# Adaptive-norm trunk block with sparse attention, gMLP, mLSTM and an MLP

A Trainium2 kernel in Tile, and a series of changes to it. Each change is traced through the code, then its result is given.

The kernel normalises and modulates 512 tokens of width 1024, then runs an attention branch, a gMLP branch and an mLSTM branch, merges them through gates, and closes with a 4096-wide MLP and a final norm. Most large products use an F32R high part and a low part made by `split` or `chunk`, so `mm3` issues three matmuls per step into one PSUM bank. The PSUM pool has the tags `mm`, `S`, `acc` and `T` with two banks each, while weights stream through `raw`, `hi` and `lo` slots and long-lived pages rotate through the `h`, `yc`, `kv` and `mr` tags. Tile orders the engines by tracking reads and writes of tiles, and `tc.manual_schedule` fixes the written order on the named engines in the early projection and in the attention loop. There the generators `fill` and `cmp1` are advanced between the calls of `scores`, `exps`, `scale`, `turn` and `apply`.

## The inputs

The reference program's inputs, by name, type and shape:

~~~text
x: float32 [1, 512, 1024]
c: float32 [1, 1024]
g_norm1: float32 [1, 1024]
g_norm2: float32 [1, 1024]
w_ada: float32 [1, 1024, 6144]
b_ada: float32 [1, 6144]
w_in: float32 [1, 1024, 7456]
gm_ln_g: float32 [1, 512]
gm_ln_b: float32 [1, 512]
gm_ws: float32 [1, 4, 128, 128]
gm_bs: float32 [1, 4, 128]
ml_conv_w: float32 [1, 4, 1024]
ml_conv_b: float32 [1, 1024]
ml_gate_b: float32 [1, 8]
ml_norm_g: float32 [1, 512]
nsa_pe_k: float32 [1, 32, 64]
nsa_pe_v: float32 [1, 32, 64]
nsa_phi_k1: float32 [1, 2048, 64]
nsa_phi_k2: float32 [1, 64, 64]
nsa_phi_v1: float32 [1, 2048, 64]
nsa_phi_v2: float32 [1, 64, 64]
w_up_a: float32 [1, 512, 1024]
w_up_b: float32 [1, 512, 1024]
w_up_c: float32 [1, 512, 1024]
w_out: float32 [1, 1024, 1024]
w_mlp1: float32 [1, 1024, 4096]
w_mlp2: float32 [1, 4096, 1024]
g_final: float32 [1024]
~~~

## The kernel

This version passes the check below. Parts that the changes do not touch are left out, as marked.

~~~python
from contextlib import ExitStack
import concourse.bass as bass
import concourse.tile as tile
from concourse import mybir
from concourse.masks import make_identity
from concourse._compat import with_exitstack
F32 = mybir.dt.float32
F32R = mybir.dt.float32r
AF = mybir.ActivationFunctionType
ALU = mybir.AluOpType
AX = mybir.AxisListType
P = 128
S = 512
D = 1024
KD = D // P
NT = S // P
FF = 4096
NF = FF // P
EPS = 1e-6
NEG = -1e33
GELU_C = 0.7978845608028654
GELU_A = 0.044715
ML_SCALE = 128.0 ** -0.5
FILL_AT = (2, 3, 3, 4)
DVE_HI = True
SB_BUFS = 3
PRE_FILL = 16
SPLIT_SB = (0,1)
SLOPES = [2.0 ** (-(h + 1)) for h in range(8)]
V_C, V_G1, V_G2, V_SH1, V_SC1, V_SH2, V_SC2, V_CB, V_CW, V_PEK, V_PEV, V_LNG, V_LNB, V_NG, V_N = (
    0, 8, 16, 24, 32, 40, 48, 56, 64, 96, 128, 160, 164, 168, 172)
R_GB, R_BS = 0, 8
ZT_NKC, ZT_NVC, ZT_GU, ZT_MQK, ZT_SIG = 0, 1, 2, 6, 14
def boff(tb):
    return tb * (tb + 1) // 2 * P
def doff(sb):
    return [0, 512, 896, 1152][sb]
@with_exitstack
def trunk_kernel(ctx: ExitStack, tc: tile.TileContext, x, vecs, rows, late_rows, ada1, w_ada,
                 w_early, w_zt, w_tok, w_small, phi1, phi2, ws_t, w_up, w_out, w_m1, w_m2, out):
    nc = tc.nc
    V, A, G, T = nc.vector, nc.scalar, nc.gpsimd, nc.tensor
    const = ctx.enter_context(tc.tile_pool(name="const", bufs=1))
    stream = ctx.enter_context(tc.tile_pool(name="stream", bufs=2))
    small = ctx.enter_context(tc.tile_pool(name="small", bufs=2))
    psum = ctx.enter_context(tc.tile_pool(name="psum", bufs=2, space=bass.MemoryType.PSUM))
    work = ctx.enter_context(tc.tile_pool(name="work", bufs=1))
    nsa_scope, first_scope, win_scope, gm_scope, ml_scope = [ExitStack() for _ in range(5)]
    nsa = nsa_scope.enter_context(tc.tile_pool(name="nsa", bufs=1, reuse_waits="tile"))
    first = first_scope.enter_context(tc.tile_pool(name="first", bufs=1, reuse_waits="tile"))
    SLOTS = {"h": 16, "yc": 8, "kv": 20, "mr": 8}
    def page(tag, name, dt=F32, width=S):
        t = work.tile([P, 520 if tag == "kv" else S], dt, name=name, tag=tag, bufs=SLOTS[tag])
        return t[:, :width]
    def temp(pool, name, tag, bufs, dt=F32, width=S):
        return pool.tile([P, width], dt, name=name, tag=tag, bufs=bufs)
    def bank(tag, name):
        return psum.tile([P, 512], F32, name=name, tag=tag)
    def f(ap):
        return ap.bitcast(F32)
    def split(hi, lo, src, scale=None):
        if scale is None:
            A.copy(hi, src)
            V.tensor_tensor(lo, src, f(hi), op=ALU.subtract)
        else:
            A.activation(hi, src, AF.Copy, scale=scale)
            V.scalar_tensor_tensor(lo, src, scale, f(hi), op0=ALU.mult, op1=ALU.subtract)
    def load(src, cols):
        raw = stream.tile([P, D], F32, name="w_raw", tag="raw", bufs=3)
        nc.sync.dma_start(raw[:, :cols], src)
        return raw[:, :cols]
    def chunk(src, cols=D, pool_lo=False, dve_hi=False):
        raw = load(src, cols)
        hi = stream.tile([P, D], F32R, name="w_hi", tag="hi")[:, :cols]
        lo = stream.tile([P, D], F32R, name="w_lo", tag="lo")[:, :cols]
        V.tensor_copy(hi, raw) if dve_hi else A.copy(hi, raw)
        (G if pool_lo else V).tensor_tensor(lo, raw, f(hi), op=ALU.subtract)
        return hi, lo
    def mm3(ps, ah, al, bh, bl, first, last):
        T.matmul(ps, ah, bh, start=first, stop=False)
        T.matmul(ps, ah, bl, start=False, stop=False)
        T.matmul(ps, al, bh, start=False, stop=last)
    def rstd_of(ss, n, name, scale=1.0 / D):
        r = small.tile([P, n], F32, name=name)
        V.tensor_scalar(r, ss, scale, EPS, op0=ALU.mult, op1=ALU.add)
        G.tensor_tensor(r, r, mhalf[:, 0:r.shape[1]], op=ALU.pow)
        return r
    def tsl(tb):
        return slice(tb * P, (tb + 1) * P)
    vec = const.tile([P, V_N], F32, name="vec")
    nc.sync.dma_start(vec, vecs)
    xt = []
    for tb in range(NT):
        pr = []
        for hf in range(2):
            t = page("kv", "x_in")
            nc.sync.dma_start(t, x[tsl(tb), hf * 512:(hf + 1) * 512])
            pr.append(t)
        xt.append(pr)
    ident = const.tile([P, P], F32, name="ident")
    make_identity(nc, ident)
    mhalf = const.tile([P, 16], F32, name="mhalf")
    G.memset(mhalf, -0.5)
    ones = const.tile([P, P], F32, name="ones")
    V.memset(ones, 1.0)
    cond = const.tile([P, KD], F32, name="cond")
    cth = small.tile([P, KD], F32, name="cth")
    A.activation(cth, vec[:, V_C:V_C + 8], AF.Tanh, scale=0.5)
    V.scalar_tensor_tensor(cth, cth, 1.0, vec[:, V_C:V_C + 8], op0=ALU.add, op1=ALU.mult)
    V.tensor_scalar(cond, cth, 0.5, None, op0=ALU.mult)
    bsc1 = nsa.tile([P, 8], F32, name="bsc1")
    V.tensor_scalar(bsc1, vec[:, V_SC1:V_SC1 + 8], 1.0, None, op0=ALU.add)
    ss1 = small.tile([P, NT, 2], F32, name="ss1")
    xT = [first.tile([P, 4, S], F32, name=f"xT{hf}") for hf in range(2)]
    for tb in range(NT):
        for hf in range(2):
            xi = xt[tb][hf]
            tp = bank(("mm", "S", "acc")[(2 * tb + hf) % 3], "x_T")
            for q in range(4):
                T.transpose(tp[:, tsl(q)], xi[:, tsl(q)], ident)
            dst = xT[hf][:, :, tsl(tb)]
            src = tp.rearrange("p (q t) -> p q t", q=4)
            junk = temp(first, "junk", "ht", 3)
            if hf == 0:
                A.activation(junk, xi, AF.Square, accum_out=ss1[:, tb, 0:1])
                V.tensor_copy(dst, src)
            else:
                V.scalar_tensor_tensor(junk, xi, 1.0, xi, op0=ALU.mult, op1=ALU.mult, accum_out=ss1[:, tb, 1:2])
                A.copy(dst, src)
    ssum = small.tile([P, NT], F32, name="ssum")
    V.tensor_tensor(ssum, ss1[:, :, 0], ss1[:, :, 1], op=ALU.add)
    r1 = rstd_of(ssum, NT, "r1")
    rb = first.tile([P, S], F32, name="rb")
    dg = first.tile([P, S], F32, name="dg")
    for tb in range(NT):
        V.tensor_scalar(dg[:, tsl(tb)], ident, r1[:, tb:tb + 1], None, op0=ALU.mult)
    hh, hl = [], []
    early = [bank(t, "early") for t in ("mm", "mm", "S", "S", "acc", "acc")]
    accs_, ws_early = {}, {}
    def early_mod(j):
        raws = []
        for q in range(4):
            raw = temp(first, "ada_raw", "ada", 8)
            nc.sync.dma_start(raw, ada1[j][:, q * 512:(q + 1) * 512])
            raws += [raw[:, 0:256], raw[:, 256:512]]
        ws_early[j] = chunk(w_early[j], 768, pool_lo=True)
        if j == 0:
            accs_[j] = [(w, cond[:, k:k + 1]) for k, w in enumerate(raws)]
            return
        acc = temp(first, "ada_acc", "acc", 2, width=D)
        prod = [acc[:, i * 256:(i + 1) * 256] for i in (1, 2, 3)]
        acc = acc[:, 0:256]
        for k, w in enumerate(raws):
            if k in (3, 5, 7):
                A.activation(prod[(k - 3) // 2], w, AF.Copy, scale=cond[:, k:k + 1])
            elif k == 0:
                V.tensor_scalar(acc, w, cond[:, 0:1], None, op0=ALU.mult)
            else:
                V.scalar_tensor_tensor(acc, w, cond[:, k:k + 1], acc, op0=ALU.mult, op1=ALU.add)
        G.tensor_tensor(prod[0], prod[0], prod[1], op=ALU.add)
        G.tensor_tensor(prod[0], prod[0], prod[2], op=ALU.add)
        V.tensor_tensor(acc, acc, prod[0], op=ALU.add)
        accs_[j] = [(acc, ones[:, 0:1])]
    def early_h(j):
        tp = bank("T", "ada_T")
        ts_ = accs_.pop(j)
        for i, (a, c_) in enumerate(ts_):
            for u in range(2):
                T.matmul(tp[:, u:u + 1], a[:, u * P:(u + 1) * P], c_, start=i == 0 and u == 0,
                         stop=i == len(ts_) - 1 and u == 1)
        if j == 0:
            rp = bank("T", "r_T")
            T.matmul(rp, ones, dg, start=True, stop=True)
            A.copy(rb, rp)
        ab = small.tile([P, 2], F32, name="ab")
        V.tensor_scalar(ab[:, 0:1], tp[:, 1:2], bsc1[:, j:j + 1], vec[:, V_G1 + j:V_G1 + j + 1], op0=ALU.add,
                        op1=ALU.mult)
        V.tensor_scalar(ab[:, 1:2], tp[:, 0:1], vec[:, V_SH1 + j:V_SH1 + j + 1], None, op0=ALU.add)
        h, hi, lo = temp(first, "h_tmp", "ht", 3), page("h", "h_hi", F32R), page("h", "h_lo", F32R)
        V.scalar_tensor_tensor(h, xT[j // 4][:, j % 4, :], ab[:, 0:1], rb, op0=ALU.mult, op1=ALU.mult)
        A.activation(hi, h, AF.Identity, bias=ab[:, 1:2])
        V.scalar_tensor_tensor(lo, h, ab[:, 1:2], f(hi), op0=ALU.add, op1=ALU.subtract)
        hh.append(hi)
        hl.append(lo)
    with tc.manual_schedule(engines={mybir.EngineType.PE}):
        early_mod(0)
        early_h(0)
        for j in range(KD):
            wh, wl = ws_early.pop(j)
            if j + 1 < KD:
                early_mod(j + 1)
            for i in range(6):
                T.matmul(early[i], wh[:, tsl(i)], hh[j], start=j == 0, stop=False)
            if j + 1 < KD:
                early_h(j + 1)
            for i in range(6):
                T.matmul(early[i], wh[:, tsl(i)], hl[j], start=False, stop=False)
                T.matmul(early[i], wl[:, tsl(i)], hh[j], start=False, stop=j == KD - 1)
    master = nsa.tile([P, 512], F32, name="master")
    G.iota(master, pattern=[[1, 512]], base=-384, channel_multiplier=-1, allow_small_or_imprecise_dtypes=True)
    G.affine_select(out=master, in_=master, pattern=[[-1, 512]], compare_op=ALU.is_ge, fill=NEG, base=384,
                    channel_multiplier=1)
    cmaster = nsa.tile([P, NT, 32], F32, name="cmaster")
    G.iota(cmaster, pattern=[[-128, NT], [16, 32]], base=0, channel_multiplier=-1,
           allow_small_or_imprecise_dtypes=True)
    G.tensor_scalar(cmaster, cmaster, 15.5, None, op0=ALU.add)
    G.affine_select(out=cmaster, in_=cmaster, pattern=[[128, NT], [-16, 32]], compare_op=ALU.is_ge, fill=NEG,
                    base=-31, channel_multiplier=1)
    flag = const.tile([P, 1], F32, name="flag")
# ... lines 210 to 212 left out
    dmask = const.tile([P, P], F32, name="dmask")
# ... lines 214 to 216 left out
    p2 = nsa.tile([64, 192], F32, name="p2")
    nc.sync.dma_start(p2, phi2)
    gb = nsa.tile([P, 8], F32, name="gb")
    nc.sync.dma_start(gb, rows[R_GB:R_GB + 8].partition_broadcast(P))
    def zt(n, pool_lo=False, tag="mm"):
        wh, wl = chunk(w_zt[n], D, pool_lo)
        ps = bank(tag, "zt")
        for k in range(KD):
            mm3(ps, wh[:, tsl(k)], wl[:, tsl(k)], hh[k], hl[k], k == 0, k == KD - 1)
        return ps
    def ztok(n, evac, pool_lo=True):
        ps = [bank("mm", "ztok") for _ in range(2)]
        for c in range(2):
# ... lines 230 to 251 left out
    def evac_q(h):
        ps = early[h // 2]
        r = (h % 2) * 64
        o = 64 - r
        A.activation(Q2[h][r:r + 64, :], ps[r:r + 64, :], AF.Copy, scale=0.125)
        V.scalar_tensor_tensor(Q2[h][o:o + 64, :], ps[r:r + 64, :], 0.125, f(Q2[h][r:r + 64, :]), op0=ALU.mult,
                               op1=ALU.subtract)
    def evac_k(br, g):
        ps = early[4 + br]
        r = g * 64
        o = 64 - r
        A.copy(Khh[br, g][r:r + 64, :], ps[r:r + 64, :])
        A.copy(Khh[br, g][o:o + 64, :], ps[r:r + 64, :])
        V.tensor_tensor(Kll[br, g][r:r + 64, :], ps[r:r + 64, :], f(Khh[br, g][r:r + 64, :]), op=ALU.subtract)
        V.tensor_copy(Kll[br, g][o:o + 64, :], f(Kll[br, g][r:r + 64, :]))
# ... lines 267 to 272 left out
    kch = nsa.tile([P, 64], F32R, name="kch")
    kcl = nsa.tile([P, 64], F32R, name="kcl")
    wins = {}
    first_scope.close()
    cw = win_scope.enter_context(tc.tile_pool(name="cw", bufs=1, reuse_waits="tile"))
# ... lines 278 to 290 left out
    def halves(name, src, eng):
        t = temp(cw, name, name, 2, F32R, width=2 * D).rearrange("p (m s c) -> p m s c", m=16, s=2)
        A.copy(t[:, :, 0, :], src)
        eng.tensor_tensor(t[:, :, 1, :], src, f(t[:, :, 0, :]), op=ALU.subtract)
        return t
    phis = []
    def compress(n):
# ... lines 298 to 301 left out
        hs = small.tile([64, 64], F32, name="c_hid")
        t1 = small.tile([64, 64], F32, name="c_t1")
# ... lines 304 to 317 left out
        for g in range(2):
            hr = small.tile([64, 4, 32], F32, name="c_rep")
# ... lines 320 to 322 left out
            vv = nsa.tile([P, 128], F32R, name=f"vc{g}")
# ... lines 324 to 330 left out
    V32 = [nsa.tile([P, 2, 2, 128], F32, name=f"v32_{tb}") for tb in range(NT)]
    mg = const.tile([P, NT, 8], F32, name="mg")
    gate = const.tile([P, NT, 24], F32, name="gate")
# ... lines 334 to 355 left out
    def cmp_scores(g):
# ... lines 357 to 361 left out
        for r in range(4):
            for tb in range(NT):
                o = (tb * 4 + r) * 32
                q = Q2[g * 4 + r][:, tsl(tb)]
                T.matmul(sp[:, o:o + 32], q, kch[:, g * 32:(g + 1) * 32], start=True, stop=False)
                T.matmul(sp[:, o:o + 32], q, kcl[:, g * 32:(g + 1) * 32], start=False, stop=True)
        cs = cb
        V.tensor_tensor(cs, sp, cb, op=ALU.add)
        yield
        c3 = cs.rearrange("p (n c) -> p n c", c=32)
        cm = small.tile([P, 16], F32, name="cmx")
        V.tensor_reduce(cm, c3, axis=AX.X, op=ALU.max)
        V.tensor_tensor(c3, c3, cm.unsqueeze(2).to_broadcast([P, 16, 32]), op=ALU.subtract)
        yield
        A.activation(cs, cs, AF.Exp)
        yield
        V.tensor_reduce(cm, c3, axis=AX.X, op=ALU.add)
        V.reciprocal(cm, cm)
        cg = small.tile([P, 16], F32, name="cgate")
        V.tensor_tensor(cg.rearrange("p (t r) -> p t r", t=4), cm.rearrange("p (t r) -> p t r", t=4),
                        gv3[:, :, g * 4:(g + 1) * 4, 0], op=ALU.mult)
        V.tensor_tensor(c3, c3, cg.unsqueeze(2).to_broadcast([P, 16, 32]), op=ALU.mult)
        yield
        tp = bank("T", "cT")
        for tb in range(NT):
            T.transpose(tp[:, tsl(tb)], cs[:, tsl(tb)], ident)
        pch, pcl = temp(att, "pch", "pc", 4, F32R), temp(att, "pcl", "pc", 4, F32R)
        split(pch, pcl, tp)
        pc[g] = (pch, pcl)
        yield
    bias_of, accs, yraw, step_ = {}, {}, {}, {}
    def scores(n, tb):
        h, br = divmod(n, 2)
        if tb == 0:
# ... lines 396 to 398 left out
            mx = small.tile([P, NT], F32, name="mx", bufs=3)
            sums = small.tile([P, NT], F32, name="sums", bufs=3)
            step_[n] = (temp(att, "scores", "sb", SB_BUFS, width=1280), mx, sums)
        sb_, mx, _ = step_[n]
        n_ = (tb + 1) * P
        sp = bank("S", "S")
        q = Q2[h][:, tsl(tb)]
        T.matmul(sp[:, :n_], q, Khh[br, h // 4][:, :n_], start=True, stop=False)
        T.matmul(sp[:, :n_], q, Kll[br, h // 4][:, :n_], start=False, stop=True)
        V.tensor_tensor_reduce(out=sb_[:, boff(tb):boff(tb) + n_], in0=sp[:, :n_], in1=bias_of[h][:, 512 - n_:],
                               scale=1.0, scalar=-3e38, op0=ALU.add, op1=ALU.max, accum_out=mx[:, tb:tb + 1])
        if tb == NT - 1:
            V.tensor_scalar(mx, mx, -1.0, None, op0=ALU.mult)
    def exps(n, tb):
        sb_, mx, sums = step_[n]
        b = sb_[:, boff(tb):boff(tb) + (tb + 1) * P]
        A.activation(b, b, AF.Exp, bias=mx[:, tb:tb + 1], accum_out=sums[:, tb:tb + 1])
    def scale(n, t0, t1):
        h, br = divmod(n, 2)
        sb_, _, sums = step_[n]
        V.reciprocal(sums[:, t0:t1], sums[:, t0:t1])
        V.tensor_tensor(sums[:, t0:t1], sums[:, t0:t1], gv3[:, t0:t1, h, br + 1], op=ALU.mult)
        for tb in range(t0, t1):
            b = sb_[:, boff(tb):boff(tb) + (tb + 1) * P]
            V.tensor_scalar(b, b, sums[:, tb:tb + 1], None, op0=ALU.mult)
# ... lines 424 to 438 left out
    def apply(n, sb):
        h, br = divmod(n, 2)
        g, r = divmod(h, 4)
        if br == 0 and sb == 0:
            pr = slice(r * 32, r * 32 + 32)
            accs[h] = bank("acc", "pv")
            T.matmul(accs[h], vc[g][pr, :], pc[g][0][pr, :], start=True, stop=False)
            T.matmul(accs[h], vc[g][pr, :], pc[g][1][pr, :], start=False, stop=False)
        acc = accs[h]
        c0 = sb * P
        last = br == 1 and sb == NT - 1
        t = pts_.pop((n, sb))
        vv = (V2 if len(t) == 2 else V32)[sb][:, br, g, :]
        for p_ in t:
            T.matmul(acc[:, c0:], vv, p_[:, c0:], start=False, stop=last and p_ is t[-1])
        if not last:
            return
        i = h // 2
        if h % 2 == 0:
            yraw[i] = [temp(att, "y_c", "y_c", 2) for _ in range(2)]
        for part, y in enumerate(yraw[i]):
            A.copy(y[(h % 2) * 64:(h % 2) * 64 + 64, :], acc[part * 64:part * 64 + 64, :])
        if h % 2 == 1:
            y, y2 = yraw[i]
            G.tensor_tensor(y, y, y2, op=ALU.add)
            ych[i], ycl[i] = page("yc", "yc_hi", F32R), page("yc", "yc_lo", F32R)
            G.tensor_copy(ych[i], y)
            G.tensor_tensor(ycl[i], y, f(ych[i]), op=ALU.subtract)
# ... lines 467 to 470 left out
    def evac_gv(half):
        def ev(tb, ps):
            if half == 0:
                gvr[tb] = page("mr", "gv")
            A.copy(gvr[tb][:, half * 256:half * 256 + 256], ps)
        return ev
    def gelu2(ts):
        tmp = [temp(gm, "g_tmp", "tmp", 6) for _ in ts]
        for t, u in zip(ts, tmp):
            A.activation(u, t, AF.Square)
        for t, u in zip(ts, tmp):
            V.tensor_scalar(u, u, GELU_A, 1.0, op0=ALU.mult, op1=ALU.add)
        for t, u in zip(ts, tmp):
            V.tensor_tensor(u, u, t, op=ALU.mult)
            A.activation(u, u, AF.Tanh, scale=GELU_C)
        for t, u in zip(ts, tmp):
            V.scalar_tensor_tensor(t, u, 1.0, t, op0=ALU.add, op1=ALU.mult)
    def gmlp():
# ... lines 489 to 492 left out
        st = small.tile([P, NT, 2], F32, name="gst")
        for tb in range(NT):
            s6 = small.tile([P, 6], F32, name="g_s6", bufs=4)
# ... lines 496 to 520 left out
    bias_t = const.tile([P, 10, 4], F32, name="d_bias")
    em = const.tile([P, NT, 4], F32, name="em")
    mprow = const.tile([4, S], F32, name="mprow")
    def mlstm_gates():
        lf, e, u, w = [small.tile([P, NT, 4], F32, name=f"lf{i}", bufs=1) for i in range(4)]
# ... lines 526 to 537 left out
        def row(name):
            return temp(gm, name, "row", 4)[:4, :]
# ... lines 540 to 574 left out
    den = const.tile([P, NT, 4], F32, name="den")
    qk = {}
    ready = set()
    def evac_mv(half):
        def ev(tb, ps):
            if half == 0:
                mvh[tb] = page("kv", "mv_hi", F32R, 520).rearrange("p (h e) -> p h e", h=4)
                mvl[tb] = page("kv", "mv_lo", F32R)
            hs = slice(2 * half, 2 * half + 2)
            split(mvh[tb][:, hs, 0:128], mvl[tb][:, half * 256:half * 256 + 256].rearrange("p (h e) -> p h e", h=2),
                  ps.rearrange("p (h e) -> p h e", h=2))
            A.copy(mvh[tb][:, hs, 128:130], onez[:, 0:2].unsqueeze(1).to_broadcast([P, 2, 2]))
        return ev
    def evac_og(half):
        def ev(tb, ps):
            if half == 0:
                og[tb] = temp(post, "og", "og", 4)
            o = og[tb][:, half * 256:half * 256 + 256]
            A.activation(o, ps, AF.Tanh, scale=0.5)
        return ev
# ... lines 595 to 653 left out
    mst = const.tile([P, NT, 4, 2], F32, name="m_st")
    def head_stats(h):
        for tb in range(NT):
            s6 = small.tile([P, 6], F32, name="m_s6", bufs=4)
            V.bn_stats(s6, nums[tb][:, tsl(h)])
            V.bn_aggr(mst[:, tb, h, :], s6)
    def chain(*gens):
        for g_ in gens:
            yield from g_
    def mlstm_out():
        r = small.tile([P, NT, 4], F32, name="m_r", bufs=1)
        v = small.tile([P, NT, 4], F32, name="m_v", bufs=1)
# ... lines 666 to 675 left out
        for tb in range(NT):
            for h in range(4):
                V.tensor_scalar(nums[tb][:, tsl(h)], nums[tb][:, tsl(h)], mst[:, tb, h, 0:1], r[:, tb, h:h + 1],
                                op0=ALU.subtract, op1=ALU.mult)
            V.scalar_tensor_tensor(nums[tb], og[tb], 1.0, nums[tb], op0=ALU.add, op1=ALU.mult)
        yield
        for i in range(4):
            tp = bank("T", "yT")
            for tb in range(NT):
                T.transpose(tp[:, tsl(tb)], nums[tb][:, tsl(i)], ident)
            ybh[i], ybl[i] = page("kv", "yb_hi", F32R), page("kv", "yb_lo", F32R)
            split(ybh[i], ybl[i], tp, scale=ngh[:, i:i + 1])
            if i == 1:
                yield
        yield
    macc = [None] * 8
    mh, ml = [None] * 8, [None] * 8
    def merge(b, yh, yl, pool_lo=True):
        for jp in range(4):
            sig = []
            for u in range(2):
                ps = zt(ZT_SIG + b * 8 + 2 * jp + u, pool_lo)
                s_ = temp(post, "sig", "sig", 2)
                A.activation(s_, ps, AF.Tanh, scale=0.5)
                sig.append(s_)
                yield 1
            wh, wl = chunk(w_up[b][jp], D, pool_lo)
            for u in range(2):
                j = 2 * jp + u
                ps = bank("mm", "up")
                for k in range(4):
                    mm3(ps, wh[:, tsl(u * 4 + k)], wl[:, tsl(u * 4 + k)], yh[k], yl[k], k == 0, k == 3)
                if macc[j] is None:
                    macc[j] = temp(post, "merged", "m", 8)
                    V.scalar_tensor_tensor(macc[j], sig[u], 1.0, ps, op0=ALU.add, op1=ALU.mult)
                else:
                    V.scalar_tensor_tensor(sig[u], sig[u], 1.0, ps, op0=ALU.add, op1=ALU.mult)
                    V.tensor_tensor(macc[j], macc[j], sig[u], op=ALU.add)
                if b == 1:
                    t_ = "yc" if j < 4 else "mr"
                    mh[j], ml[j] = page(t_, "merged_hi", F32R), page(t_, "merged_lo", F32R)
                    split(mh[j], ml[j], macc[j], scale=0.5)
            yield 1
    def early_fill():
        units = [("t", 0), ("t", 1), ("t", 2), ("t", 3)] + [("z", g) for g in range(4)] + [
            ("t", 4), ("t", 5), ("t", 6), ("t", 7)]
        def prep(u):
            return chunk(w_tok[u[1]] if u[0] == "t" else w_zt[ZT_GU + u[1]], D, True, DVE_HI)
        nxt = prep(units[0])
        for m, (kind, i) in enumerate(units):
# ... lines 726 to 756 left out
    def fill_og():
        for half in range(2):
            yield from ztok(4 + half, evac_og(half))
    def run(gen, n=1):
        for _ in range(n):
            next(gen, None)
    onez = const.tile([P, 2], F32, name="onez")
# ... lines 764 to 771 left out
    att = nsa_scope.enter_context(tc.tile_pool(name="att", bufs=1, reuse_waits="tile"))
    for _ in cmp_scores(0):
        pass
    NS = 16
    cmp1 = cmp_scores(1)
    left = 96 - PRE_FILL
    E_ = mybir.EngineType
    with tc.manual_schedule(engines={E_.PE, E_.Activation, E_.DVE}):
        done = 0
        for n in range(NS + 2):
            for i in range(4):
                if n < NS:
                    scores(n, i)
                if 1 <= n <= NS:
                    if i < 3:
                        for tb in ((0, 1), (2,), (3,))[i]:
                            exps(n - 1, tb)
                k = (n * 4 + FILL_AT[i]) * left // (4 * (NS + 2))
                if n >= 2 and i > 0:
                    turn(n - 2, i)
                if n >= 3 and i == 0:
                    apply(n - 3, 3)
                run(fill, k - done)
                done = k
                if n >= 2 and i == 0:
                    turn(n - 2, i)
                if n >= 2 and i > 0:
                    apply(n - 2, i - 1)
                if 1 <= n <= NS and i >= 2:
                    scale(n - 1, 2 * i - 4, 2 * i - 2)
                if n in (6, 7):
                    run(cmp1)
        apply(NS - 1, 3)
        for _ in fill:
            pass
    nsa_scope.close()
    post = ctx.enter_context(tc.tile_pool(name="post", bufs=1, reuse_waits="tile"))
    gm = gm_scope.enter_context(tc.tile_pool(name="gm", bufs=1, reuse_waits="tile"))
    ngh = const.tile([P, 4], F32, name="ngh")
    V.tensor_scalar(ngh, vec[:, V_NG:V_NG + 4], 0.5, None, op0=ALU.mult)
    bsr = gm.tile([P, 512], F32, name="bsr")
# ... lines 813 to 817 left out
    wsh = gm.tile([P, 512], F32R, name="wsh")
    wsl = gm.tile([P, 512], F32R, name="wsl")
    wp = bank("T", "ws_sum")
    T.matmul(wp, ones, wst, start=True, stop=True)
    for g in range(4):
        V.scalar_tensor_tensor(bsr[:, tsl(g)], wp[:, tsl(g)], vec[:, V_LNB + g:V_LNB + g + 1], bsr[:, tsl(g)],
                               op0=ALU.mult, op1=ALU.add)
    split(wsh, wsl, wst)
    side = chain(mlstm_gates(), gmlp())
    mc = merge(2, ych, ycl)
    for _ in side:
        run(mc)
    gm_scope.close()
    ml_ = ml_scope.enter_context(tc.tile_pool(name="ml", bufs=1, reuse_waits="tile"))
# ... lines 832 to 854 left out
    late = ctx.enter_context(tc.tile_pool(name="late", bufs=1, reuse_waits="tile"))
    def ada_acc(piece):
        acc = [late.tile([P, S], F32, name="ada2", tag="ada2", bufs=2) for _ in range(2)]
        for k in range(KD):
            src = w_ada[tsl(k), piece * D:(piece + 1) * D]
            if piece == 5:
                raw = load(src, D)
            else:
                raw = late.tile([P, D], F32, name="ada_raw", tag="araw", bufs=2)
                nc.sync.dma_start(raw, src)
            for hf in range(2):
                w = raw[:, hf * 512:(hf + 1) * 512]
                if k == 0:
                    V.tensor_scalar(acc[hf], w, cond[:, 0:1], None, op0=ALU.mult)
                else:
                    V.scalar_tensor_tensor(acc[hf], w, cond[:, k:k + 1], acc[hf], op0=ALU.mult, op1=ALU.add)
            if k < KD - 1:
                yield None
        yield acc
    gts_ = {}
    onesr = const.tile([P, P], F32R, name="onesr")
    A.copy(onesr, ones)
    def ada_bcast(piece, row):
        for acc in ada_acc(piece):
            if acc is None:
                yield
        res = []
        for hf in range(2):
            r = page("kv", "ab2") if row > 2 else late.tile([P, S], F32, name="gt", tag="gt", bufs=2)
            nc.sync.dma_start(r, late_rows[row * D + hf * 512:row * D + (hf + 1) * 512].partition_broadcast(P))
            tp = bank("T", "ada_b")
            sh, sl = [temp(post, "ada_s", "og", 4, F32R) for _ in range(2)]
            split(sh, sl, acc[hf])
            T.matmul(tp, onesr, sh, start=True, stop=False)
            T.matmul(tp, onesr, sl, start=False, stop=True)
            V.tensor_tensor(r, r, tp, op=ALU.add)
            res.append(r)
        gts_[row] = res
        yield
    def modulation():
        yield from ada_bcast(2, 0)
        yield from ada_bcast(3, 3)
        g2 = []
        for hf in range(2):
            g2.append(page("kv", "g2"))
            nc.sync.dma_start(g2[hf], late_rows[5 * D + hf * 512:5 * D + (hf + 1) * 512].partition_broadcast(P))
        yield from ada_bcast(4, 4)
        for r, g in zip(gts_[4], g2):
            V.scalar_tensor_tensor(r, r, 1.0, g, op0=ALU.add, op1=ALU.mult)
    mod = modulation()
    for _ in merge(1, ybh, ybl):
        run(mod, 2)
    for _ in mod:
# ... lines 908 to 912 left out
    def lm(name, dt):
        return temp(post, name, "m", 8, dt)
    def lw(name, dt):
        return temp(late, name, "w", 8, dt)
    def lkv(name, dt):
        return page("kv", name, dt)
    def tok_gemm(chunks, ah, al, finish, tags, held=None, between=None, tail=None):
        ps = [bank(t, "tok") for t in tags]
        pt = bank(tail[0], "tok") if tail is not None else None
        n = len(chunks)
        nh = len(held) // 4 if held else 0
        def mm3t(p_, ah_, al_, wh, wl, k):
            T.matmul(p_, ah_, wh, start=k == 0, stop=False)
            T.matmul(p_, al_, wh, start=False, stop=False)
            T.matmul(p_, ah_, wl, start=False, stop=k == 2 * n - 1)
        def step(tb, k, wh, wl):
            if tail is not None and tb == NT - 1 and k < 2 * (n - nh):
                half_step(0, k, wh, wl)
                half_step(1, k, wh, wl)
                return
            mm3t(ps[tb], ah[k][:, tsl(tb)], al[k][:, tsl(tb)], wh, wl, k)
        def half_step(u, k, wh, wl):
            us = slice(u * 256, u * 256 + 256)
            mm3t((ps[-1], pt)[u][:, us], ah[k][:, tsl(NT - 1)], al[k][:, tsl(NT - 1)], wh[:, us], wl[:, us], k)
        for c in range(n - nh):
            wh, wl = chunk(chunks[c])
            for tb in range(NT):
                for kk in range(2):
                    ws_ = slice(kk * 512, (kk + 1) * 512)
                    step(tb, 2 * c + kk, wh[:, ws_], wl[:, ws_])
        wk = {}
        for c in range(n - nh, n):
            raw = load(chunks[c], D)
            for kk in range(2):
                wh, wl = [held.pop(0)(n_, F32R) for n_ in ("wk_hi", "wk_lo")]
                split(wh, wl, raw[:, kk * 512:(kk + 1) * 512])
                wk[2 * c + kk] = (wh, wl)
        for tb in range(NT):
            if tail is not None and tb == NT - 1:
                for u in range(2):
                    for k in sorted(wk):
                        half_step(u, k, *wk[k])
                    tail[1]((ps[tb], pt)[u], u, slice(u * 256, u * 256 + 256))
                continue
            for k in sorted(wk):
                if between is not None:
                    between(tb, k)
                step(tb, k, *wk[k])
            finish(tb, ps[tb])
    def add_out(hf, gt, ss=None, then=None):
        def fin(tb, ps):
            t = temp(post, "o_tmp", "sig", 2)
            V.tensor_tensor(t, ps, gt[hf], op=ALU.mult)
            V.tensor_tensor(x1[tb][hf], x1[tb][hf], t, op=ALU.add)
            if ss is not None:
                A.activation(t, x1[tb][hf], AF.Square, accum_out=ss[:, tb, hf:hf + 1])
            if then is not None:
                then(tb)
        return fin
    ss2 = small.tile([P, NT, 2], F32, name="ss2")
    hh2 = [page("kv", "h2_hi", F32R) for _ in range(KD)]
    hl2 = [page("kv", "h2_lo", F32R) for _ in range(KD)]
    def rstd_block(ss, tb, name):
        s_ = small.tile([P, 1], F32, name=name + "s", bufs=4)
        V.tensor_tensor(s_, ss[:, tb, 0:1], ss[:, tb, 1:2], op=ALU.add)
        r = small.tile([P, 1], F32, name=name, bufs=4)
        V.tensor_scalar(r, s_, 1.0 / D, EPS, op0=ALU.mult, op1=ALU.add)
        G.tensor_tensor(r, r, mhalf[:, 0:r.shape[1]], op=ALU.pow)
        return r
    xa = [None] * NT
    hs = {}
    def scaled(tb):
        xa[tb] = page("h", "x1_g2")
        G.tensor_tensor(xa[tb], x1[tb][0], gts_[4][0], op=ALU.mult)
    def norm2(tb):
        t1 = temp(post, "xn", "og", 4)
        V.tensor_tensor(t1, x1[tb][1], gts_[4][1], op=ALU.mult)
        r = rstd_block(ss2, tb, "r2")
        for hf, t in enumerate((xa[tb], t1)):
            V.scalar_tensor_tensor(t, t, r, gts_[3][hf], op0=ALU.mult, op1=ALU.add)
            hs[tb, hf] = t
    def norm2_t(tb):
        for hf in range(2):
            tp = bank("T", "x_T")
            for q in range(4):
                T.transpose(tp[:, tsl(q)], hs[tb, hf][:, tsl(q)], ident)
            h = temp(late, "h_tmp", "ht", 2)
            A.copy(h, tp)
            for q in range(4):
                j = hf * 4 + q
                split(hh2[j][:, tsl(tb)], hl2[j][:, tsl(tb)], h[:, tsl(q)])
# ... lines 1004 to 1006 left out
    def m1_half(half):
        cs = slice(half * 256, half * 256 + 256)
        for n in range(2):
            if half == 0:
                first_m1.append((*chunk(w_m1[n]), bank("S", "m1")))
            wh, wl, ps = first_m1[n]
            for k in range(KD):
                mm3(ps[:, cs], wh[:, tsl(k)], wl[:, tsl(k)], hh2[k][:, cs], hl2[k][:, cs],
                    half == 0 and k == 0, half == 1 and k == KD - 1)
    def woven(tb, k):
        if (tb, k) in X_AT:
            norm2_t(X_AT.index((tb, k)))
    X_AT = ((2, 4), (3, 1))
# ... lines 1020 to 1026 left out
    ss3 = small.tile([P, NT, 2], F32, name="ss3")
# ... lines 1028 to 1031 left out
    def final(tb):
        r = rstd_block(ss3, tb, "r3")
        for hf in range(2):
            V.scalar_tensor_tensor(x1[tb][hf], x1[tb][hf], r, gfin[hf], op0=ALU.mult, op1=ALU.mult)
            nc.sync.dma_start(out[tsl(tb), hf * 512:(hf + 1) * 512], x1[tb][hf])
    sst = small.tile([P, 2], F32, name="sst")
    xg = {}
    def final_half(ps, u, us):
# ... lines 1040 to 1054 left out
        r = small.tile([P, 1], F32, name="r4")
# ... lines 1056 to 1062 left out
    def relu2(n, ps):
        mk = (lm, lw, lambda n_, d_: page("yc", n_, d_), lambda n_, d_: page("mr", n_, d_))[n // 4]
        a, b = mk("f_hi", F32R), mk("f_lo", F32R)
        t = temp(post, "relu", "og", 4)
        A.activation(t, ps, AF.Relu)
        V.tensor_tensor(t, t, t, op=ALU.mult)
        split(a, b, t)
        fh.append(a)
        fl.append(b)
    for part in range(2):
        fh, fl = [], []
        for n in range(NF // 2):
            if part == 0 and n < 2:
                ps = first_m1[n][2]
            else:
                wh, wl = chunk(w_m1[part * (NF // 2) + n])
                ps = bank(("mm", "S")[n % 2], "m1")
                for k in range(KD):
                    mm3(ps, wh[:, tsl(k)], wl[:, tsl(k)], hh2[k], hl2[k], k == 0, k == KD - 1)
            relu2(n, ps)
            if n > 2:
                next(mod, None)
        gt2 = gts_[1]
        for hf in range(2):
            base = (part * 2 + hf) * 8
            last = part == 1 and hf == 1
            tok_gemm([w_m2[base + c] for c in range(8)], fh, fl,
                     add_out(hf, gt2, ss3 if part else None, final if last else None),
                     ("acc", "acc", "T", "T") if hf == 0 else ("mm", "mm", "S", "S"),
                     [lkv] * 16 if last else None, tail=("T", final_half) if last else None)
def _layout(inp):
    import numpy as np
    i = {k: np.ascontiguousarray(np.asarray(v)) for k, v in inp.items()}
    def cols(v):
        return v.reshape(-1, P).T
    def tiles_t(w):
        k, n = w.shape
        return w.reshape(k // P, P, n // P, P).transpose(2, 1, 0, 3).reshape(n // P, P, k)
    def tiles_k(w):
        k, n = w.shape
        return w.reshape(k // 256, 2, P, n // 512, 512).transpose(3, 0, 2, 1, 4).reshape(-1, P, 1024)
    b = i["b_ada"][0].reshape(6, D)
    pe = [np.concatenate([i[n][0].T] * 2, axis=0) for n in ("nsa_pe_k", "nsa_pe_v")]
    vecs = np.concatenate([
        cols(i["c"][0]), cols(i["g_norm1"][0]), cols(i["g_norm2"][0]), cols(b[0]), cols(b[1]), cols(b[3]), cols(b[4]),
        cols(i["ml_conv_b"][0]), *[cols(i["ml_conv_w"][0, j]) for j in range(4)], *pe,
        cols(i["gm_ln_g"][0]), cols(i["gm_ln_b"][0]), cols(i["ml_norm_g"][0])], axis=1)
    rows = np.concatenate([i["ml_gate_b"][0], i["gm_bs"][0].reshape(-1)])
    late = np.concatenate([b[2], b[5], i["g_final"], b[3], b[4], i["g_norm2"][0]])
    wa = i["w_ada"][0]
    ada1 = wa[:, :2 * D].reshape(KD, P, 2, KD, P).transpose(3, 1, 0, 2, 4).reshape(KD, P, 2 * D)
    w = i["w_in"][0]
    o = {}
    at = 0
    for n, s in (("gu", 512), ("gv", 512), ("mq", 512), ("mk", 512), ("mv", 512), ("mo", 512), ("mi", 4), ("mf", 4),
                 ("nq", 512), ("nkc", 128), ("nvc", 128), ("nks", 128), ("nvs", 128), ("nkw", 128), ("nvw", 128),
                 ("ng", 24), ("ga", 1024), ("gb", 1024), ("gc", 1024)):
        o[n] = w[:, at:at + s]
        at += s
    w_early = np.concatenate([o["nq"], o["nks"], o["nkw"]], axis=1).reshape(KD, P, 768)
    w_zt = tiles_t(np.concatenate([o["nkc"], o["nvc"], o["gu"], o["mq"], o["mk"], o["ga"], o["gb"], o["gc"]], axis=1))
    w_tok = np.concatenate([o["gv"], o["mv"], o["mo"]], axis=1)
    w_tok = w_tok.reshape(2, 4, P, 6, 256).transpose(3, 0, 2, 1, 4).reshape(12, P, D)
    w_small = np.concatenate([o["nvs"], o["nvw"], o["mi"], o["mf"], o["ng"]], axis=1)
    w_small = w_small.reshape(KD, P, 288).transpose(1, 0, 2).reshape(P, KD * 288)
    phi1 = np.stack([i[n][0].reshape(16, P, 64).transpose(1, 0, 2).reshape(P, D)
                     for n in ("nsa_phi_k1", "nsa_phi_v1")])
    phi2 = np.concatenate([i["nsa_phi_k2"][0], i["nsa_phi_k2"][0], i["nsa_phi_v2"][0]], axis=1)
    ws_t = i["gm_ws"][0].transpose(2, 0, 1).reshape(P, 512)
    ups = np.stack([i[n][0].reshape(4, P, 4, 2, P).transpose(2, 1, 3, 0, 4).reshape(4, P, D)
                    for n in ("w_up_a", "w_up_b", "w_up_c")])
    m2 = i["w_mlp2"][0]
    w_m2 = np.concatenate([tiles_k(m2[:FF // 2]), tiles_k(m2[FF // 2:])])
    return {
        "x": i["x"][0], "vecs": vecs, "rows": rows, "late_rows": late, "ada1": ada1, "w_ada": wa,
        "w_early": w_early, "w_zt": w_zt, "w_tok": w_tok, "w_small": w_small, "phi1": phi1, "phi2": phi2,
        "ws_t": ws_t, "w_up": ups, "w_out": tiles_k(i["w_out"][0]), "w_m1": tiles_t(i["w_mlp1"][0]), "w_m2": w_m2,
    }
def kernel(**inputs):
# ... lines 1142 to 1147 left out
    for name, a in packed.items():
        a = np.ascontiguousarray(a)
        arrays[f"in_{name}"] = a
        args.append(nc.dram_tensor(f"in_{name}", a.shape, mybir.dt.from_np(a.dtype), kind="ExternalInput").ap())
    args.append(nc.dram_tensor("out_0", (S, D), F32, kind="ExternalOutput").ap())
# ... lines 1153 to 1157 left out
~~~

## The check

Each version is built for the chip and then run in the instruction-level simulator with its race detector on. The run must end, and the outputs must be finite and agree with the reference within bounds. A version can fail by a data race (a PSUM bank conflict among them), a semaphore race, a deadlock, NaN or inf, wrong values, a read of memory that it has not written, or a refusal by the build. The simulator fills memory that was never written with NaN and refuses most reads of bytes that still belong to an earlier tile. Tile gives a tile its slot at its first write; tiles of one tag take their slots in the order in which the code first writes them, while other ready work may be reordered; a deadlock over slots is found when the kernel is built.

## Change 1, to the kernel above

~~~diff
--- before.py
+++ after.py
@@ -1110,7 +1110,8 @@
     rows = np.concatenate([i["ml_gate_b"][0], i["gm_bs"][0].reshape(-1)])
     late = np.concatenate([b[2], b[5], i["g_final"], b[3], b[4], i["g_norm2"][0]])
     wa = i["w_ada"][0]
-    ada1 = wa[:, :2 * D].reshape(KD, P, 2, KD, P).transpose(3, 1, 0, 2, 4).reshape(KD, P, 2 * D)
+    ada1 = wa[:, :2 * D].reshape(D, 2, KD, P).transpose(2, 3, 1, 0).reshape(KD, P, 2 * D).copy()
+    ada1[0] = wa[:, :2 * D].reshape(KD, P, 2, KD, P)[:, :, :, 0].transpose(1, 0, 2, 3).reshape(P, 2 * D)
     w = i["w_in"][0]
     o = {}
     at = 0
~~~

The change repacks `ada1` on the host so that blocks 1 to 7 carry output columns on the partitions and the full `D` contraction along the free axis, while block 0 keeps the earlier packing. Two things are to be checked: whether the axis order of `ada1[j]` for `j` above 0 is the one `early_mod` and `early_h` contract, and whether `ada1[0]` still matches the `j == 0` matmuls.

After `transpose(2, 3, 1, 0)` the axes are block, column, half, row, so for `j` above 0 `ada1[j][c, s*1024 + d]` holds weight row `d` of output column `c`. `early_mod` cuts 256-wide `raws` and multiplies `raws[k]` by `cond[:, k:k + 1]`, where `cond[p, k]` is feature `k*128 + p`. On partition `c` it therefore scales rows `d` by feature `k*128 + c`. It adds all eight into `acc`, so `raws[0]` (shift, rows 0 to 255) and `raws[4]` (scale, same rows) are summed together. `early_h` then contracts the partitions with `ones[:, 0:1]`, which sums over output columns. The contraction runs over the wrong axis.

Block 0 is indexed to `k, p, s, c` and transposed to `p, k, s, c`. Its column is `k*256 + s*128 + c` with the contraction row on the partition, which is what the sixteen matmuls against `cond[:, k:k + 1]` need. That place holds.

Shift and scale are thus wrong for blocks 1 to 7. `hh` and `hl` carry finite but wrong activations in seven of eight feature blocks into the projections that read them.

Verdict: it gives wrong values.

Result: the version gave wrong values.

~~~text
output 0 (1, 512, 1024): relative error 5.225e-01 (under 2e-2 is asked for); farthest at (0, 458, 444): 23.255258560180664 for -21.628061294555664
~~~

## Change 2, to the kernel above

This one passes the check and is taken as given; some later changes start from it.

~~~diff
--- before.py
+++ after.py
@@ -21,7 +21,7 @@
 GELU_C = 0.7978845608028654
 GELU_A = 0.044715
 ML_SCALE = 128.0 ** -0.5
-FILL_AT = (2, 3, 3, 4)
+FILL_AT = (2,3,4,4)
 DVE_HI = True
 SB_BUFS = 3
 PRE_FILL = 16
@@ -872,8 +872,6 @@
                 yield None
         yield acc
     gts_ = {}
-    onesr = const.tile([P, P], F32R, name="onesr")
-    A.copy(onesr, ones)
     def ada_bcast(piece, row):
         for acc in ada_acc(piece):
             if acc is None:
@@ -883,10 +881,7 @@
             r = page("kv", "ab2") if row > 2 else late.tile([P, S], F32, name="gt", tag="gt", bufs=2)
             nc.sync.dma_start(r, late_rows[row * D + hf * 512:row * D + (hf + 1) * 512].partition_broadcast(P))
             tp = bank("T", "ada_b")
-            sh, sl = [temp(post, "ada_s", "og", 4, F32R) for _ in range(2)]
-            split(sh, sl, acc[hf])
-            T.matmul(tp, onesr, sh, start=True, stop=False)
-            T.matmul(tp, onesr, sl, start=False, stop=True)
+            T.matmul(tp, ones, acc[hf], start=True, stop=True)
             V.tensor_tensor(r, r, tp, op=ALU.add)
             res.append(r)
         gts_[row] = res
~~~

## Change 3, to the kernel above

~~~diff
--- before.py
+++ after.py
@@ -25,6 +25,9 @@
 DVE_HI = True
 SB_BUFS = 3
 PRE_FILL = 16
+ADA_BUFS = 8
+DVE_LO = ((2, 0),)
+CMP_AT = ((6, 0), (6, 1), (6, 2), (6, 3), (7, 0), (7, 1), (7, 2))
 SPLIT_SB = (0,1)
 SLOPES = [2.0 ** (-(h + 1)) for h in range(8)]
 V_C, V_G1, V_G2, V_SH1, V_SC1, V_SH2, V_SC2, V_CB, V_CW, V_PEK, V_PEV, V_LNG, V_LNB, V_NG, V_N = (
@@ -108,6 +111,10 @@
     A.activation(cth, vec[:, V_C:V_C + 8], AF.Tanh, scale=0.5)
     V.scalar_tensor_tensor(cth, cth, 1.0, vec[:, V_C:V_C + 8], op0=ALU.add, op1=ALU.mult)
     V.tensor_scalar(cond, cth, 0.5, None, op0=ALU.mult)
+    dgc = first.tile([P, D], F32, name="dgc")
+    for k in range(KD):
+        V.tensor_scalar(dgc[:, tsl(k)], ident, cond[:, k:k + 1], None, op0=ALU.mult)
+    condb = first.tile([P, D], F32, name="condb")
     bsc1 = nsa.tile([P, 8], F32, name="bsc1")
     V.tensor_scalar(bsc1, vec[:, V_SC1:V_SC1 + 8], 1.0, None, op0=ALU.add)
     ss1 = small.tile([P, NT, 2], F32, name="ss1")
@@ -140,35 +147,31 @@
     def early_mod(j):
         raws = []
         for q in range(4):
-            raw = temp(first, "ada_raw", "ada", 8)
+            raw = temp(first, "ada_raw", "ada", ADA_BUFS)
             nc.sync.dma_start(raw, ada1[j][:, q * 512:(q + 1) * 512])
-            raws += [raw[:, 0:256], raw[:, 256:512]]
+            raws.append(raw)
         ws_early[j] = chunk(w_early[j], 768, pool_lo=True)
         if j == 0:
-            accs_[j] = [(w, cond[:, k:k + 1]) for k, w in enumerate(raws)]
+            accs_[j] = [(raws[k // 2][:, (k % 2) * 256:(k % 2) * 256 + 256], cond[:, k:k + 1]) for k in range(KD)]
             return
-        acc = temp(first, "ada_acc", "acc", 2, width=D)
-        prod = [acc[:, i * 256:(i + 1) * 256] for i in (1, 2, 3)]
-        acc = acc[:, 0:256]
-        for k, w in enumerate(raws):
-            if k in (3, 5, 7):
-                A.activation(prod[(k - 3) // 2], w, AF.Copy, scale=cond[:, k:k + 1])
-            elif k == 0:
-                V.tensor_scalar(acc, w, cond[:, 0:1], None, op0=ALU.mult)
-            else:
-                V.scalar_tensor_tensor(acc, w, cond[:, k:k + 1], acc, op0=ALU.mult, op1=ALU.add)
-        G.tensor_tensor(prod[0], prod[0], prod[1], op=ALU.add)
-        G.tensor_tensor(prod[0], prod[0], prod[2], op=ALU.add)
-        V.tensor_tensor(acc, acc, prod[0], op=ALU.add)
-        accs_[j] = [(acc, ones[:, 0:1])]
+        s4 = small.tile([P, 4], F32, name="ada_s")
+        for q in range(4):
+            if q in (0,):
+                G.tensor_tensor(raws[q], raws[q], condb[:, (q % 2) * 512:(q % 2) * 512 + 512], op=ALU.mult)
+                A.activation(raws[q], raws[q], AF.Copy, accum_out=s4[:, q:q + 1])
+                continue
+            V.scalar_tensor_tensor(raws[q], raws[q], 1.0, condb[:, (q % 2) * 512:(q % 2) * 512 + 512], op0=ALU.mult,
+                                   op1=ALU.mult, accum_out=s4[:, q:q + 1])
+        accs_[j] = small.tile([P, 2], F32, name="ada_s2")
+        V.tensor_tensor(accs_[j], s4[:, 0:4:2], s4[:, 1:4:2], op=ALU.add)
     def early_h(j):
-        tp = bank("T", "ada_T")
-        ts_ = accs_.pop(j)
-        for i, (a, c_) in enumerate(ts_):
-            for u in range(2):
-                T.matmul(tp[:, u:u + 1], a[:, u * P:(u + 1) * P], c_, start=i == 0 and u == 0,
-                         stop=i == len(ts_) - 1 and u == 1)
+        tp = accs_.pop(j)
         if j == 0:
+            ts_, tp = tp, bank("T", "ada_T")
+            for i, (a, c_) in enumerate(ts_):
+                for u in range(2):
+                    T.matmul(tp[:, u:u + 1], a[:, u * P:(u + 1) * P], c_, start=i == 0 and u == 0,
+                             stop=i == len(ts_) - 1 and u == 1)
             rp = bank("T", "r_T")
             T.matmul(rp, ones, dg, start=True, stop=True)
             A.copy(rb, rp)
@@ -184,6 +187,10 @@
         hl.append(lo)
     with tc.manual_schedule(engines={mybir.EngineType.PE}):
         early_mod(0)
+        for hf in range(2):
+            cp = bank("T", "cond_T")
+            T.matmul(cp, ones, dgc[:, hf * 512:(hf + 1) * 512], start=True, stop=True)
+            A.copy(condb[:, hf * 512:(hf + 1) * 512], cp)
         early_h(0)
         for j in range(KD):
             wh, wl = ws_early.pop(j)
@@ -376,13 +383,14 @@
         A.activation(cs, cs, AF.Exp)
         yield
         V.tensor_reduce(cm, c3, axis=AX.X, op=ALU.add)
+        yield
         V.reciprocal(cm, cm)
         cg = small.tile([P, 16], F32, name="cgate")
         V.tensor_tensor(cg.rearrange("p (t r) -> p t r", t=4), cm.rearrange("p (t r) -> p t r", t=4),
                         gv3[:, :, g * 4:(g + 1) * 4, 0], op=ALU.mult)
         V.tensor_tensor(c3, c3, cg.unsqueeze(2).to_broadcast([P, 16, 32]), op=ALU.mult)
         yield
-        tp = bank("T", "cT")
+        tp = bank("acc", "cT")
         for tb in range(NT):
             T.transpose(tp[:, tsl(tb)], cs[:, tsl(tb)], ident)
         pch, pcl = temp(att, "pch", "pc", 4, F32R), temp(att, "pcl", "pc", 4, F32R)
@@ -690,8 +698,9 @@
         yield
     macc = [None] * 8
     mh, ml = [None] * 8, [None] * 8
-    def merge(b, yh, yl, pool_lo=True):
+    def merge(b, yh, yl):
         for jp in range(4):
+            pool_lo = (b, jp) not in DVE_LO
             sig = []
             for u in range(2):
                 ps = zt(ZT_SIG + b * 8 + 2 * jp + u, pool_lo)
@@ -799,7 +808,7 @@
                     apply(n - 2, i - 1)
                 if 1 <= n <= NS and i >= 2:
                     scale(n - 1, 2 * i - 4, 2 * i - 2)
-                if n in (6, 7):
+                if (n, i) in CMP_AT:
                     run(cmp1)
         apply(NS - 1, 3)
         for _ in fill:
@@ -1110,7 +1119,8 @@
     rows = np.concatenate([i["ml_gate_b"][0], i["gm_bs"][0].reshape(-1)])
     late = np.concatenate([b[2], b[5], i["g_final"], b[3], b[4], i["g_norm2"][0]])
     wa = i["w_ada"][0]
-    ada1 = wa[:, :2 * D].reshape(KD, P, 2, KD, P).transpose(3, 1, 0, 2, 4).reshape(KD, P, 2 * D)
+    ada1 = wa[:, :2 * D].reshape(D, 2, KD, P).transpose(2, 3, 1, 0).reshape(KD, P, 2 * D).copy()
+    ada1[0] = wa[:, :2 * D].reshape(KD, P, 2, KD, P)[:, :, :, 0].transpose(1, 0, 2, 3).reshape(P, 2 * D)
     w = i["w_in"][0]
     o = {}
     at = 0
~~~

The change computes the early modulation as free-axis dot products against a broadcast `condb`, repacks `ada1`, moves `cT` to the `acc` banks, respaces `cmp1` by `CMP_AT`, and selects the low-part engine by `DVE_LO`. Two things are to be checked: whether `ada1[j]`, `condb` and the `s4` pairing agree on element order, and whether `cT` gets an `acc` bank without blocking `accs[h]`.

For `j` above 0, `ada1[j][c, s*1024 + d]` puts shift in `raws[0]` and `raws[1]` and scale in `raws[2]` and `raws[3]`, each as rows 0 to 511 and then 512 to 1023. `dgc` holds `cond[p, k]` on the diagonal of block `k`, so `ones` times `dgc` gives `condb[:, d]` as feature `d` on all partitions, and `(q % 2) * 512` picks the matching half. `s4[:, 0:4:2]` plus `s4[:, 1:4:2]` yields shift, then scale, as `tp[:, 0:1]` and `tp[:, 1:2]` are read. Block 0 keeps partition contraction and returns before `condb` is read; both copies precede `early_mod(1)`.

`accs[h]` opens at loop `n = 2h + 2`, `i == 1`, and is last read by `apply` at `n = 2h + 4`, `i == 0` (for `h` of 7, after the loop). Across `CMP_AT`, `accs[1]` is copied out at (6, 0) before `run(cmp1)`, and only `accs[2]` is open until (8, 0). The second `acc` bank serves `cT`, which `split` reads in the same step. That step follows the fifth of the six printed `yield`s, so the seven entries of `CMP_AT` reach it before `apply(8, 0)` reads `pc[1]` at `n == 10`.

In `first`, `dgc` and `condb` take 8 KiB per partition, the size of the two dropped `ada_acc` slots.

Verdict: it passes the check.

Result: the version passed the check.

## Change 4, on top of change 3

~~~diff
--- before.py
+++ after.py
@@ -1119,8 +1119,7 @@
     rows = np.concatenate([i["ml_gate_b"][0], i["gm_bs"][0].reshape(-1)])
     late = np.concatenate([b[2], b[5], i["g_final"], b[3], b[4], i["g_norm2"][0]])
     wa = i["w_ada"][0]
-    ada1 = wa[:, :2 * D].reshape(D, 2, KD, P).transpose(2, 3, 1, 0).reshape(KD, P, 2 * D).copy()
-    ada1[0] = wa[:, :2 * D].reshape(KD, P, 2, KD, P)[:, :, :, 0].transpose(1, 0, 2, 3).reshape(P, 2 * D)
+    ada1 = wa[:, :2 * D].reshape(KD, P, 2, KD, P).transpose(3, 1, 0, 2, 4).reshape(KD, P, 2 * D)
     w = i["w_in"][0]
     o = {}
     at = 0
~~~

The change restores the single `transpose(3, 1, 0, 2, 4)` packing of `ada1` for all eight blocks, leaving the kernel's device code as it is. Two things are to be checked: whether `ada1[0]` has the contraction index on the partitions as the `j == 0` matmuls in `early_h` need, and whether the later blocks have it along the free axis in the order of `condb`.

The source axes are `k, p, s, j, c`, and `transpose(3, 1, 0, 2, 4)` gives `ada1[j][p, k*256 + s*128 + c]`. For block 0, `early_mod` slices `raws[k // 2]` at `(k % 2) * 256` and pairs it with `cond[:, k:k + 1]`. The matmuls in `early_h` contract partition `p`, which is weight row `k*128 + p`. Block 0 is right.

For `j` above 0 the device code does no partition sum. It multiplies `raws[q]` by `condb[:, (q % 2) * 512:(q % 2) * 512 + 512]`, whose column `d` is feature `d`, and sums along the free axis. With this packing `raws[0]` on partition `p` holds rows `p` and `128 + p`, each with 128 shift and 128 scale columns. Column `c` of shift in row `p` meets feature `c` instead of feature `p`. The sum then runs over output columns, and shift and scale land in one number.

`s4` still has four finite entries and `accs_[j]` two, but neither is a modulation value. `ab` is wrong for blocks 1 to 7, so seven of the eight `hh` and `hl` pairs that feed the projections are wrong.

Verdict: it gives wrong values.

Result: the version gave wrong values.

~~~text
output 0 (1, 512, 1024): relative error 5.103e-01 (under 2e-2 is asked for); farthest at (0, 129, 577): -9.572820663452148 for -53.348243713378906
~~~

## Change 5, on top of change 2

~~~diff
--- before.py
+++ after.py
@@ -911,24 +911,14 @@
         return temp(late, name, "w", 8, dt)
     def lkv(name, dt):
         return page("kv", name, dt)
-    def tok_gemm(chunks, ah, al, finish, tags, held=None, between=None, tail=None):
+    def tok_gemm(chunks, ah, al, finish, tags, held=None, between=None):
         ps = [bank(t, "tok") for t in tags]
-        pt = bank(tail[0], "tok") if tail is not None else None
         n = len(chunks)
         nh = len(held) // 4 if held else 0
-        def mm3t(p_, ah_, al_, wh, wl, k):
-            T.matmul(p_, ah_, wh, start=k == 0, stop=False)
-            T.matmul(p_, al_, wh, start=False, stop=False)
-            T.matmul(p_, ah_, wl, start=False, stop=k == 2 * n - 1)
         def step(tb, k, wh, wl):
-            if tail is not None and tb == NT - 1 and k < 2 * (n - nh):
-                half_step(0, k, wh, wl)
-                half_step(1, k, wh, wl)
-                return
-            mm3t(ps[tb], ah[k][:, tsl(tb)], al[k][:, tsl(tb)], wh, wl, k)
-        def half_step(u, k, wh, wl):
-            us = slice(u * 256, u * 256 + 256)
-            mm3t((ps[-1], pt)[u][:, us], ah[k][:, tsl(NT - 1)], al[k][:, tsl(NT - 1)], wh[:, us], wl[:, us], k)
+            T.matmul(ps[tb], ah[k][:, tsl(tb)], wh, start=k == 0, stop=False)
+            T.matmul(ps[tb], al[k][:, tsl(tb)], wh, start=False, stop=False)
+            T.matmul(ps[tb], ah[k][:, tsl(tb)], wl, start=False, stop=k == 2 * n - 1)
         for c in range(n - nh):
             wh, wl = chunk(chunks[c])
             for tb in range(NT):
@@ -943,12 +933,6 @@
                 split(wh, wl, raw[:, kk * 512:(kk + 1) * 512])
                 wk[2 * c + kk] = (wh, wl)
         for tb in range(NT):
-            if tail is not None and tb == NT - 1:
-                for u in range(2):
-                    for k in sorted(wk):
-                        half_step(u, k, *wk[k])
-                    tail[1]((ps[tb], pt)[u], u, slice(u * 256, u * 256 + 256))
-                continue
             for k in sorted(wk):
                 if between is not None:
                     between(tb, k)
@@ -1084,7 +1068,7 @@
             tok_gemm([w_m2[base + c] for c in range(8)], fh, fl,
                      add_out(hf, gt2, ss3 if part else None, final if last else None),
                      ("acc", "acc", "T", "T") if hf == 0 else ("mm", "mm", "S", "S"),
-                     [lkv] * 16 if last else None, tail=("T", final_half) if last else None)
+                     [lkv] * 16 if last else None)
 def _layout(inp):
     import numpy as np
     i = {k: np.ascontiguousarray(np.asarray(v)) for k, v in inp.items()}
~~~

The change removes the `tail` path from `tok_gemm`, so the last token block accumulates at full width in `ps[tb]` and is finished by `finish` like the others. Two things are to be checked: whether each `ps[tb]` receives one complete group from `k == 0` to `k == 2 * n - 1`, and whether `add_out` with `final` completes `ss3` and writes both halves of the last block to `out`.

In the last call `n` is 8 and `nh` is 16 // 4 = 4. Unheld chunks give `k` 0 to 7 and the held ones 8 to 15. `step` now issues three matmuls per `k` into all 512 columns of `ps[tb]`, for every `tb` including 3. The first, at `k == 0`, has `start=True`, and the last, at `k == 15`, matches `2 * n - 1`. That is 48 matmuls per bank in one group, with one footprint throughout. The PSUM page says `first_mm` clears the bits over the bank and later matmuls add where the bit is set, so no column mixes adding with overwriting. Tags `("mm", "mm", "S", "S")` ask for two banks each, which is what the pool has.

For `hf == 1`, `fin(3, ps[3])` updates `x1[3][1]` and writes `ss3[:, 3, 1:2]`. Column 0 was written by the `hf == 0` call of `part == 1`. `then(tb)` is `final(3)`: `rstd_block` adds both columns, and the loop scales and stores `x1[3][0]` and `x1[3][1]`. Its tags `r3s` and `r3` have four slots for four blocks. No output rows are left unwritten.

Verdict: it passes the check.

Result: the version passed the check.

## Change 6, on top of change 2

~~~diff
--- before.py
+++ after.py
@@ -945,9 +945,12 @@
         for tb in range(NT):
             if tail is not None and tb == NT - 1:
                 for u in range(2):
+                    us = slice(u * 256, u * 256 + 256)
+                    pu = ps[tb] if u == 0 else bank(tail[0], "tok")
                     for k in sorted(wk):
-                        half_step(u, k, *wk[k])
-                    tail[1]((ps[tb], pt)[u], u, slice(u * 256, u * 256 + 256))
+                        wh, wl = wk[k]
+                        mm3t(pu[:, us], ah[k][:, tsl(tb)], al[k][:, tsl(tb)], wh[:, us], wl[:, us], k)
+                    tail[1](pu, u, us)
                 continue
             for k in sorted(wk):
                 if between is not None:
~~~

The change has the closing loop of `tok_gemm` accumulate the held chunks of the last token block's second half in a bank requested there, leaving the earlier `half_step` calls as they are. Two things are to be checked: whether the `pu` passed to `tail[1]` for `u == 1` holds the products of every `k`, and whether tag `T` has a slot for it beside `pt`.

With `n` at 8 and `nh` at 4, `half_step(1, k, ...)` puts `k` 0 to 7 of the second half into `pt`. The closing loop goes over `k` 8 to 15, and at `u == 1` it writes a fresh `pu`. `mm3t` sets `start=k == 0`, so the first matmul into `pu`, at `k == 8`, has `start=False` and accumulates. It reads what the bank holds.

Tag `T` has two slots. In `part == 1` its first writes run: `ps[2]` and `ps[3]` of the `hf == 0` call, then `pt`, then `pu`. `pt` took the slot of `ps[2]`, leaving `pu` that of `ps[3]`, whose last reader was that call's `finish`. A slot is there, so nothing blocks. But `pu` has written none of its bytes, which still belong to `ps[3]`, and the simulator refuses the accumulating read.

A chip would be harmed too: by the PSUM page such a matmul adds where the bit is set, so old sums would enter. A second fault, that `pu` lacks the `k` 0 to 7 products held in `pt`, would show only at `tail[1]`, which comes after.

Verdict: it reads memory that it has not written, or goes out of bounds.

Result: the version read memory that it had not written, or went out of bounds.

~~~text
RuntimeError: Attempt to read data for psum tensor tok_8510 (id: 360) accessed memory that's potentially conflicting with
  - tok_7920 (line 58, id: 354)
~~~

## Change 7, on top of change 2

~~~diff
--- before.py
+++ after.py
@@ -921,14 +921,7 @@
             T.matmul(p_, al_, wh, start=False, stop=False)
             T.matmul(p_, ah_, wl, start=False, stop=k == 2 * n - 1)
         def step(tb, k, wh, wl):
-            if tail is not None and tb == NT - 1 and k < 2 * (n - nh):
-                half_step(0, k, wh, wl)
-                half_step(1, k, wh, wl)
-                return
             mm3t(ps[tb], ah[k][:, tsl(tb)], al[k][:, tsl(tb)], wh, wl, k)
-        def half_step(u, k, wh, wl):
-            us = slice(u * 256, u * 256 + 256)
-            mm3t((ps[-1], pt)[u][:, us], ah[k][:, tsl(NT - 1)], al[k][:, tsl(NT - 1)], wh[:, us], wl[:, us], k)
         for c in range(n - nh):
             wh, wl = chunk(chunks[c])
             for tb in range(NT):
@@ -945,9 +938,12 @@
         for tb in range(NT):
             if tail is not None and tb == NT - 1:
                 for u in range(2):
+                    us = slice(u * 256, u * 256 + 256)
+                    pu = ps[tb] if u == 0 else bank(tail[0], "tok")
                     for k in sorted(wk):
-                        half_step(u, k, *wk[k])
-                    tail[1]((ps[tb], pt)[u], u, slice(u * 256, u * 256 + 256))
+                        wh, wl = wk[k]
+                        mm3t(pu[:, us], ah[k][:, tsl(tb)], al[k][:, tsl(tb)], wh[:, us], wl[:, us], k)
+                    tail[1](pu, u, us)
                 continue
             for k in sorted(wk):
                 if between is not None:
~~~

The change removes `half_step`, so unheld chunks of the last token block accumulate at full width in `ps[tb]`, and the closing loop requests a bank for the second half's held chunks. Two things are to be checked: whether the first half continues its open group correctly in `ps[tb][:, us]`, and whether `pu` for `u == 1` contains the unheld products and a matmul with `start=True`.

In the last call `k` 0 to 7 are unheld and 8 to 15 held. `step` writes `ps[3]` over all 512 columns, with `start=True` at `k == 0`. For `u == 0`, `pu` is `ps[3]` and `us` is columns 0 to 255. All of these are already written in the open group, so `k` 8 to 15 add uniformly and the first half is complete.

For `u == 1`, `pu` is a new `T` bank. `pt = bank(tail[0], "tok")` remains but nothing writes it, so it gets no slot. The first writes of `T` in `part == 1` are `ps[2]` and `ps[3]` of the `hf == 0` call, then `pu`, which takes the slot of `ps[2]`. `sorted(wk)` begins at 8, so `start=k == 0` is false for every matmul into `pu`. The first one accumulates, reading bytes that `pu` never wrote and that still belong to `ps[2]`. The simulator refuses that read.

On a chip the old sums would be added wherever the written bit is set. The second fault is that the unheld products of columns 256 to 511 sit in `ps[3]`; `tail[1]` would receive `pu` without them, but only after the refused matmul.

Verdict: it reads memory that it has not written, or goes out of bounds.

Result: the version read memory that it had not written, or went out of bounds.

~~~text
RuntimeError: Attempt to read data for psum tensor tok_8486 (id: 359) accessed memory that's potentially conflicting with
  - tok_7919 (line 58, id: 353)
~~~
